# Rebalancing the preparation matmuls that PE interleaves with each chunk of the fused RWKV scan

A Trainium2 kernel in raw Bass, reviewed for correctness before it was run.

## The reference

~~~python
import jax
import jax.numpy as jnp
from jax import lax
import numpy as np
D_MODEL = 1024
BATCH = 1
SEQ = 1024
DEPTH = 2
DEC_BATCH = 8
DEC_SEQ = 16
PAST_LEN = 256
CHUNK = 64
QBLOCK = 128
RMS_EPS = 1e-6
NEG_BIG = -1e30
RWKV_HEADS = 8
RWKV_HEAD_DIM = 64
RWKV_WIDTH = RWKV_HEADS * RWKV_HEAD_DIM
DECAY_LORA = 64
AAA_LORA = 64
RWKV_SHIFT_WIDTH = 3 * RWKV_WIDTH + DECAY_LORA + AAA_LORA
GN_EPS = 64e-5
MLA_HEADS = 8
MLA_NOPE = 64
MLA_ROPE = 32
MLA_V = 64
MLA_Q_LORA = 384
MLA_KV_LORA = 256
MLA_WIDTH = MLA_HEADS * MLA_V
ROPE_THETA = 10000.0
SB_HEADS = 8
SB_HEAD_DIM = 64
SB_WIDTH = SB_HEADS * SB_HEAD_DIM
N_BRANCH = 3
IN_SIZES = (RWKV_SHIFT_WIDTH, RWKV_WIDTH, MLA_Q_LORA, MLA_KV_LORA, MLA_ROPE, MLA_WIDTH,
            SB_WIDTH, SB_WIDTH, SB_WIDTH, SB_WIDTH, N_BRANCH * D_MODEL)
D_IN = (RWKV_SHIFT_WIDTH + RWKV_WIDTH + MLA_Q_LORA + MLA_KV_LORA + MLA_ROPE + MLA_WIDTH
        + 4 * SB_WIDTH + N_BRANCH * D_MODEL)
RWKV_SIZES = (RWKV_WIDTH, RWKV_WIDTH, RWKV_WIDTH, DECAY_LORA, AAA_LORA)
kernel_name = "hybrid_rwkv7_mla_stickbreaking_stream_step"
def _split(x, sizes):
    return jnp.split(x, np.cumsum(sizes)[:-1].tolist(), axis=-1)
def rms_norm(x, g, eps=RMS_EPS):
    xf = x.astype(jnp.float32)
    return xf * lax.rsqrt(jnp.mean(xf * xf, axis=-1, keepdims=True) + eps) * g.astype(jnp.float32)
def rope(x, pos):
    half = MLA_ROPE // 2
    inv = ROPE_THETA ** (-jnp.arange(half, dtype=jnp.float32) / half)
    ang = pos.astype(jnp.float32)[..., None] * inv
    cos, sin = jnp.cos(ang), jnp.sin(ang)
    x1, x2 = x[..., :half], x[..., half:]
    return jnp.concatenate([x1 * cos - x2 * sin, x1 * sin + x2 * cos], axis=-1)
def sweep_queries(fn, q, q_pos):
    T = q.shape[1]
    if T <= QBLOCK or T % QBLOCK:
        return fn(q, q_pos)
    nb = T // QBLOCK
    qb = jnp.moveaxis(q.reshape(q.shape[0], nb, QBLOCK, *q.shape[2:]), 1, 0)
    pb = q_pos.reshape(nb, QBLOCK)
    ob = lax.map(lambda args: fn(args[0], args[1]), (qb, pb))
    return jnp.moveaxis(ob, 0, 1).reshape(q.shape[0], T, *ob.shape[3:])
def chunk_softmax_attn(q, k, v, q_pos, k_pos):
    s = jnp.einsum('bqhd,bshd->bhqs', q, k).astype(jnp.float32) * (q.shape[-1] ** -0.5)
    mask = (k_pos // CHUNK)[None, :] <= (q_pos // CHUNK)[:, None]
    p = jax.nn.softmax(jnp.where(mask, s, NEG_BIG), axis=-1)
    return jnp.einsum('bhqs,bshd->bqhd', p, v.astype(jnp.float32))
def stick_breaking_attn(q, k, v, q_pos, k_pos):
    z = jnp.einsum('bqhd,bshd->bhqs', q, k).astype(jnp.float32) * (q.shape[-1] ** -0.5)
    mask = k_pos[None, :] < q_pos[:, None]
    log_1mb = jnp.where(mask, jax.nn.log_sigmoid(-z), 0.0)
    suffix = lax.cumsum(log_1mb, axis=3, reverse=True) - log_1mb
    a = jnp.where(mask, jnp.exp(jax.nn.log_sigmoid(z) + suffix), 0.0)
    return jnp.einsum('bhqs,bshd->bqhd', a, v.astype(jnp.float32))
def rwkv7_branch(p_shift, past_shift, S0, P, l):
    B, T, _ = p_shift.shape
    H, N = RWKV_HEADS, RWKV_HEAD_DIM
    prev = jnp.concatenate([past_shift.astype(p_shift.dtype), p_shift[:, :-1]], axis=1)
    xs = p_shift + (prev - p_shift) * P['rwkv_mu'][l]
    r, k, v, wd, ad = _split(xs, RWKV_SIZES)
    w_log = -jax.nn.softplus(-(P['rwkv_w0'][l] + jnp.tanh(wd) @ P['rwkv_w_up'][l])) - 0.5
    a = jax.nn.sigmoid(P['rwkv_a0'][l] + ad @ P['rwkv_a_up'][l])
    hd = lambda t: t.astype(jnp.float32).reshape(B, T, H, N)
    r, k, v, a = hd(r), hd(k), hd(v), hd(a)
    decay = jnp.exp(-jnp.exp(hd(w_log)))
    kk = k * P['rwkv_k_k'][l].reshape(H, N)
    kk = kk / jnp.maximum(jnp.sqrt(jnp.sum(kk * kk, axis=-1, keepdims=True)), 1e-12)
    k = k * (1.0 + (a - 1.0) * P['rwkv_k_a'][l].reshape(H, N))
    def step(S, inp):
        r_t, w_t, k_t, v_t, kk_t, a_t = inp
        sa = jnp.einsum('bhij,bhj->bhi', S, -kk_t)
        S = (S * w_t[:, :, None, :] + sa[..., :, None] * (kk_t * a_t)[..., None, :]
             + v_t[..., :, None] * k_t[..., None, :])
        return S, jnp.einsum('bhij,bhj->bhi', S, r_t)
    S_fin, ys = lax.scan(step, S0.astype(jnp.float32),
                         tuple(jnp.moveaxis(t, 1, 0) for t in (r, decay, k, v, kk, a)))
    y = jnp.moveaxis(ys, 0, 1)
    mu = jnp.mean(y, axis=-1, keepdims=True)
    var = jnp.mean(jnp.square(y - mu), axis=-1, keepdims=True)
    y = ((y - mu) * lax.rsqrt(var + GN_EPS)).reshape(B, T, RWKV_WIDTH) * P['rwkv_gn_g'][l] + P['rwkv_gn_b'][l]
    bonus = jnp.sum(r * k * P['rwkv_r_k'][l].reshape(H, N), axis=-1, keepdims=True) * v
    return y + bonus.reshape(B, T, RWKV_WIDTH), S_fin, p_shift[:, -1:]
def mla_branch(cq_raw, ckv_raw, kr_raw, past_ckv, past_kr, q_pos, k_pos, P, l):
    B, T, _ = cq_raw.shape
    q = (rms_norm(cq_raw, P['mla_q_norm'][l]) @ P['mla_w_uq'][l]).reshape(B, T, MLA_HEADS, MLA_NOPE + MLA_ROPE)
    q_nope = rms_norm(q[..., :MLA_NOPE], P['mla_qn_nope'][l])
    q_rope = rope(rms_norm(q[..., MLA_NOPE:], P['mla_qn_rope'][l]), q_pos[:, None])
    c_kv = rms_norm(ckv_raw, P['mla_kv_norm'][l])
    k_rope = rope(rms_norm(kr_raw, P['mla_kn_rope'][l]), q_pos)
    ckv_all = jnp.concatenate([past_ckv, c_kv], axis=1)
    kr_all = jnp.concatenate([past_kr, k_rope], axis=1)
    S = ckv_all.shape[1]
    kv = (ckv_all @ P['mla_w_ukv'][l]).reshape(B, S, MLA_HEADS, MLA_NOPE + MLA_V)
    k_nope = rms_norm(kv[..., :MLA_NOPE], P['mla_kn_nope'][l])
    v = kv[..., MLA_NOPE:]
    k = jnp.concatenate([k_nope, jnp.broadcast_to(kr_all[:, :, None, :].astype(jnp.float32),
                                                  (B, S, MLA_HEADS, MLA_ROPE))], axis=-1)
    qf = jnp.concatenate([q_nope, q_rope], axis=-1)
    o = sweep_queries(lambda qb, pb: chunk_softmax_attn(qb, k, v, pb, k_pos), qf, q_pos)
    return o.reshape(B, T, MLA_WIDTH), c_kv, k_rope
def sb_branch(q_raw, k_raw, v_raw, past_k, past_v, q_pos, k_pos):
    B, T, _ = q_raw.shape
    q = q_raw.reshape(B, T, SB_HEADS, SB_HEAD_DIM)
    k_new = k_raw.reshape(B, T, SB_HEADS, SB_HEAD_DIM)
    v_new = v_raw.reshape(B, T, SB_HEADS, SB_HEAD_DIM)
    k_all = jnp.concatenate([past_k, k_new], axis=1)
    v_all = jnp.concatenate([past_v, v_new], axis=1)
    o = sweep_queries(lambda qb, pb: stick_breaking_attn(qb, k_all, v_all, pb, k_pos), q, q_pos)
    return o.reshape(B, T, SB_WIDTH), k_new, v_new
def layer(x, c, q_pos, past, P, l):
    S0, shift0, ckv0, kr0, k0, v0 = past
    past_len = ckv0.shape[1]
    k_pos = jnp.concatenate([jnp.arange(past_len, dtype=jnp.int32), q_pos])
    mod = jax.nn.silu(c.astype(jnp.float32)) @ P['w_ada'][l] + P['b_ada'][l]
    shift, scale, gate = jnp.split(mod[:, None, :], 3, axis=-1)
    h = rms_norm(x, P['norm_g'][l]) * (1.0 + scale) + shift
    proj = h @ P['w_in'][l]
    pr, zA, cq, ckv, kr, zB, sq, sk, sv, zC, gates = _split(proj, IN_SIZES)
    yA, S1, shift1 = rwkv7_branch(pr, shift0, S0, P, l)
    yB, ckv1, kr1 = mla_branch(cq, ckv, kr, ckv0, kr0, q_pos, k_pos, P, l)
    yC, k1, v1 = sb_branch(sq, sk, sv, k0, v0, q_pos, k_pos)
    gA, gB, gC = jnp.split(jax.nn.sigmoid(gates), 3, axis=-1)
    merged = (gA * ((yA * jax.nn.silu(zA)) @ P['w_br_rwkv'][l])
              + gB * ((yB * jax.nn.silu(zB)) @ P['w_br_mla'][l])
              + gC * ((yC * jax.nn.silu(zC)) @ P['w_br_sb'][l]))
    x = x + gate * (merged @ P['w_out'][l])
    return x, (S1, shift1, ckv1, kr1, k1, v1)
def trunk(x, c, q_pos, pasts, P):
    new = []
    for l in range(DEPTH):
        x, st = layer(x, c, q_pos, pasts[l], P, l)
        new.append(st)
    stacked = [jnp.stack([st[i] for st in new], axis=0) for i in range(6)]
    return x, stacked
def setup_inputs(seed: int = 0) -> dict:
    key = jax.random.key(seed)
    ks = iter(jax.random.split(key, 48))
    f32 = jnp.float32
    def nrm(shape, scale=1.0):
        return jax.random.normal(next(ks), shape, f32) * scale
    def gain(shape):
        return 1.0 + nrm(shape, 0.05)
    D, L = D_MODEL, DEPTH
    return {
        'x_prompt': nrm((BATCH, SEQ, D)),
        'x_sample': nrm((DEC_BATCH, DEC_SEQ, D)),
        'state_rwkv_wkv': nrm((L, DEC_BATCH, RWKV_HEADS, RWKV_HEAD_DIM, RWKV_HEAD_DIM), 0.5),
        'state_rwkv_shift': nrm((L, DEC_BATCH, 1, RWKV_SHIFT_WIDTH)),
        'cache_mla_ckv': nrm((L, DEC_BATCH, PAST_LEN, MLA_KV_LORA)),
        'cache_mla_krope': nrm((L, DEC_BATCH, PAST_LEN, MLA_ROPE)),
        'cache_sb_k': nrm((L, DEC_BATCH, PAST_LEN, SB_HEADS, SB_HEAD_DIM)),
        'cache_sb_v': nrm((L, DEC_BATCH, PAST_LEN, SB_HEADS, SB_HEAD_DIM)),
        'c_prompt': nrm((BATCH, D)),
        'c_sample': nrm((DEC_BATCH, D)),
        'w_ada': nrm((L, D, 3 * D), 0.5 * D ** -0.5),
        'b_ada': nrm((L, 3 * D), 0.02),
        'norm_g': gain((L, D)),
        'w_in': nrm((L, D, D_IN), D ** -0.5),
        'rwkv_mu': jax.random.uniform(next(ks), (L, RWKV_SHIFT_WIDTH), f32),
        'rwkv_w0': nrm((L, RWKV_WIDTH), 0.5),
        'rwkv_w_up': nrm((L, DECAY_LORA, RWKV_WIDTH), 0.5 * DECAY_LORA ** -0.5),
        'rwkv_a0': nrm((L, RWKV_WIDTH), 0.5),
        'rwkv_a_up': nrm((L, AAA_LORA, RWKV_WIDTH), 0.5 * AAA_LORA ** -0.5),
        'rwkv_k_k': 0.85 + nrm((L, RWKV_WIDTH), 0.05),
        'rwkv_k_a': gain((L, RWKV_WIDTH)),
        'rwkv_r_k': nrm((L, RWKV_WIDTH), 0.1),
        'rwkv_gn_g': gain((L, RWKV_WIDTH)),
        'rwkv_gn_b': nrm((L, RWKV_WIDTH), 0.02),
        'w_br_rwkv': nrm((L, RWKV_WIDTH, D), RWKV_WIDTH ** -0.5),
        'mla_q_norm': gain((L, MLA_Q_LORA)),
        'mla_w_uq': nrm((L, MLA_Q_LORA, MLA_HEADS * (MLA_NOPE + MLA_ROPE)), MLA_Q_LORA ** -0.5),
        'mla_kv_norm': gain((L, MLA_KV_LORA)),
        'mla_w_ukv': nrm((L, MLA_KV_LORA, MLA_HEADS * (MLA_NOPE + MLA_V)), MLA_KV_LORA ** -0.5),
        'mla_qn_nope': gain((L, MLA_NOPE)),
        'mla_qn_rope': gain((L, MLA_ROPE)),
        'mla_kn_nope': gain((L, MLA_NOPE)),
        'mla_kn_rope': gain((L, MLA_ROPE)),
        'w_br_mla': nrm((L, MLA_WIDTH, D), MLA_WIDTH ** -0.5),
        'w_br_sb': nrm((L, SB_WIDTH, D), SB_WIDTH ** -0.5),
        'w_out': nrm((L, D, D), D ** -0.5),
    }
def reference(x_prompt, x_sample, state_rwkv_wkv, state_rwkv_shift, cache_mla_ckv, cache_mla_krope,
              cache_sb_k, cache_sb_v, c_prompt, c_sample, w_ada, b_ada, norm_g, w_in, rwkv_mu, rwkv_w0,
              rwkv_w_up, rwkv_a0, rwkv_a_up, rwkv_k_k, rwkv_k_a, rwkv_r_k, rwkv_gn_g, rwkv_gn_b, w_br_rwkv,
              mla_q_norm, mla_w_uq, mla_kv_norm, mla_w_ukv, mla_qn_nope, mla_qn_rope, mla_kn_nope,
              mla_kn_rope, w_br_mla, w_br_sb, w_out):
    P = dict(w_ada=w_ada, b_ada=b_ada, norm_g=norm_g, w_in=w_in, rwkv_mu=rwkv_mu, rwkv_w0=rwkv_w0,
             rwkv_w_up=rwkv_w_up, rwkv_a0=rwkv_a0, rwkv_a_up=rwkv_a_up, rwkv_k_k=rwkv_k_k,
             rwkv_k_a=rwkv_k_a, rwkv_r_k=rwkv_r_k, rwkv_gn_g=rwkv_gn_g, rwkv_gn_b=rwkv_gn_b,
             w_br_rwkv=w_br_rwkv, mla_q_norm=mla_q_norm, mla_w_uq=mla_w_uq, mla_kv_norm=mla_kv_norm,
             mla_w_ukv=mla_w_ukv, mla_qn_nope=mla_qn_nope, mla_qn_rope=mla_qn_rope,
             mla_kn_nope=mla_kn_nope, mla_kn_rope=mla_kn_rope, w_br_mla=w_br_mla, w_br_sb=w_br_sb,
             w_out=w_out)
    Bp, Tp = x_prompt.shape[0], x_prompt.shape[1]
    Bs, Ts = x_sample.shape[0], x_sample.shape[1]
    past_len = cache_mla_ckv.shape[2]
    dt = x_prompt.dtype
    empty = (jnp.zeros((Bp, RWKV_HEADS, RWKV_HEAD_DIM, RWKV_HEAD_DIM), jnp.float32),
             jnp.zeros((Bp, 1, RWKV_SHIFT_WIDTH), dt),
             jnp.zeros((Bp, 0, MLA_KV_LORA), dt),
             jnp.zeros((Bp, 0, MLA_ROPE), dt),
             jnp.zeros((Bp, 0, SB_HEADS, SB_HEAD_DIM), dt),
             jnp.zeros((Bp, 0, SB_HEADS, SB_HEAD_DIM), dt))
    pos_p = jnp.arange(Tp, dtype=jnp.int32)
    y_prompt, st_p = trunk(x_prompt, c_prompt, pos_p, [empty] * DEPTH, P)
    wkv_p, shift_p, ckv_p, krope_p, sbk_p, sbv_p = st_p
    pasts_s = [(state_rwkv_wkv[l], state_rwkv_shift[l], cache_mla_ckv[l], cache_mla_krope[l],
                cache_sb_k[l], cache_sb_v[l]) for l in range(DEPTH)]
    pos_s = past_len + jnp.arange(Ts, dtype=jnp.int32)
    y_sample, st_s = trunk(x_sample, c_sample, pos_s, pasts_s, P)
    wkv_s, shift_s, ckv_s, krope_s, sbk_s, sbv_s = st_s
    return (y_prompt, y_sample, wkv_p, shift_p, ckv_p, krope_p, sbk_p, sbv_p,
            wkv_s, shift_s, ckv_s, krope_s, sbk_s, sbv_s)
_drawn_inputs = setup_inputs
def setup_inputs(seed=0):
    import zlib
    import numpy as np
    out = dict(_drawn_inputs(seed))
    spreads = {}
    factors = {'cache_mla_ckv': 3.894,
     'cache_mla_krope': 7.368,
     'cache_sb_k': 4.172,
     'rwkv_k_k': 3.707,
     'rwkv_gn_g': 7.599,
     'rwkv_gn_b': 8.0,
     'mla_q_norm': 8.0,
     'mla_w_uq': 4.059,
     'mla_qn_nope': 8.0,
     'mla_qn_rope': 8.0,
     'mla_kn_nope': 8.0}
    for name, (base, spread) in spreads.items():
        noise = np.random.default_rng([zlib.crc32(name.encode()), seed]).standard_normal(out[name].shape)
        drawn = base * np.exp(spread * noise) if base else spread * noise
        out[name] = jnp.asarray(drawn.astype(out[name].dtype))
    for name, factor in factors.items():
        out[name] = (out[name] * factor).astype(out[name].dtype)
    return out
~~~

## The kernel before

This version passed the check below.

Parts that the change does not touch are left out, as marked.

~~~python
from contextlib import ExitStack, contextmanager
from dataclasses import dataclass
import numpy as np
import concourse.bass as bass
from concourse import mybir
ALU = mybir.AluOpType
ACT = mybir.ActivationFunctionType
AX = mybir.AxisListType
F32 = mybir.dt.float32
P = 128
D = 1024
KD = D // P
L = 2
TP = 1024
NB = 8
TS = 16
PAST = 256
T = TP + NB * TS
NT = T // P
NPT = TP // P
TG = 384
NTG = T // TG
HP = 4
RW = 1664
W0 = 512
QL, KVL, RP = 384, 256, 32
QK = 96
SK = PAST + TS
LAYERS = L
NEG = -1e30
PADW = 1 + TP + NB * (TS + 1)
G_R, G_K, G_V, G_LORA, G_ZA, G_ZB, G_SQ, G_SK, G_ZC, G_GATE = 0, 4, 8, 12, 13, 17, 21, 25, 29, 33
G_SV = G_GATE + 3 * KD
NCH = G_SV + 4
ROWS = T + NB * PAST
NRT = ROWS // P
E_HALF = float(np.exp(-0.5))
CONST_WIDTHS = [("ident", P), ("blockones", P), ("block32", P), ("sbtake", P), ("sbpass", P),
# ... lines 39 to 42 left out
CONST_AT, CONST_COLS = {}, 0
# ... lines 44 to 46 left out
CONST_RESIDENT = CONST_AT["reset"][0]
# ... lines 48 to 93 left out
class Stages:
# ... lines 95 to 97 left out
    def stage(self, *names):
# ... lines 99 to 101 left out
        for n in names:
            sems.append(nc.alloc_semaphore(f"{n}_{self.k}", **({} if self.first is None else {"num": self.first + len(sems)})))
# ... lines 104 to 106 left out
        with ExitStack() as ctx:
            def sb(name, shape, dt=F32):
                return ctx.enter_context(nc.sbuf_tensor(f"{name}_{self.k}", shape, dt))
# ... lines 110 to 113 left out
        for s in sems:
            nc.release_semaphore(s)
def build(nc, A, O, only=None):
    with ExitStack() as ctx:
        def sbt(name, shape, dt=F32):
            return ctx.enter_context(nc.sbuf_tensor(name, shape, dt))
        S = Stages(nc)
        ps = ctx.enter_context(nc.psum_tensor("banks", [P, 8, 512], F32))
# ... lines 122 to 128 left out
        yg = nc.dram_tensor("y_gated", (3, HP, P, T), F32).ap()
        gates = nc.dram_tensor("gate_rows", (P, 2, D), F32).ap()
        zg = nc.dram_tensor("latent_gates", (HP, P, T), F32).ap()
        q_rope = nc.dram_tensor("query_rope", (2, P, T), F32).ap()
        x_copied = nc.alloc_semaphore("x_copied")
# ... lines 134 to 151 left out
def modulation(nc, S, A, l, ps, con, gates, x_state, hT):
    ident = con("ident")
    V, ACTE = nc.vector, nc.scalar
    NC, NG = 1 + NB, 3 * D // 512
# ... lines 156 to 159 left out
    with S.stage(*names) as (block, sb, (c_loaded, b_loaded, gates_stored, w0_loaded, w1_loaded, x0_loaded, x1_loaded, x2_loaded, tanh_done, silu_done, cT_ready, cT_copied,
# ... lines 161 to 164 left out
        X = sb("x_rows", [P, NT, D])
# ... lines 166 to 308 left out
def rwkv(nc, S, A, O, l, ps, con, hT, yg, zg):
    ident = con("ident")
    with ExitStack() as ctx:
        lora = ctx.enter_context(nc.sbuf_tensor("lora", [P, T], F32))
        def keep(name, shape):
            return ctx.enter_context(nc.sbuf_tensor(name, shape, F32))
        R = RwkvTiles(
            RW=[keep(f"a_r_and_w{i}", [P, NT, 6, 64]) for i in range(2)], WS=keep("w_sample", [P, P]), BK=keep("b_swapped_and_k", [P, 2, T]), vT=keep("v_transposed", [P, T]),
            bonus=[keep(f"bonus{i}", [P, T]) for i in range(2)], zs=[keep(f"silu_z{i}", [P, T]) for i in range(2)],
            pend=[keep(f"decay_of_chunk{i}", [P, TP // 64 + NB]) for i in range(2)], par=[keep(f"parameters{i}", [P, 14]) for i in range(2)],
            TM=keep("bk_and_vu_rows", [P, NT, 4, P]), SI=keep("scores_r", [P, NPT, 2, P]), SS=keep("scores_r_sample", [P, 2, 2 * P]),
            Z=keep("z_solved", [P, NT, P]), kT=keep("k_shifted", [P, T]), w=[keep(f"w_piece{i}", [P, KD, P]) for i in range(2)],
# ... lines 321 to 421 left out
def rwkv_solve(nc, S, A, l, ps, con, T_, h, nx):
# ... lines 423 to 425 left out
    TM, SI, SS, Z = T_.TM, T_.SI, T_.SS, T_.Z
    names = ("lower_ready", "rows_ready", "rows_copied", "scores_ready", "sc_masked", "masked", "akv_ready", "akv_copied", "power_ready", "power_copied",
             "e_ready", "e_added", "xg_ready", "xg_copied", "q_ready", "q_added", "w_rows", "w_ready", "w_copied", "scores_read", "first_loaded", "vec", "act_own")
    with S.stage(*names) as (block, sb, (lower_ready, rows_ready, rows_copied, scores_ready, sc_masked, masked, akv_ready, akv_copied, power_ready, power_copied,
                                         e_ready, e_added, xg_ready, xg_copied, q_ready, q_added, w_rows, w_ready, w_copied, scores_read, first_loaded, vec, act_own)):
        SC = [sb(f"scores_a{s}", [P, 2, 2 * P]) for s in range(2)]
        PW = [[sb(f"power1_{s}", [P, 2, 2 * P]) for s in range(2)], [sb("power2", [P, 2, 2 * P])] * 2, [sb("power4", [P, 2, 2 * P])] * 2]
        P8 = sb("power8", [P, 2, P])
        ET = [sb(f"inverseT{s}", [P, 2, P]) for s in range(2)]
        LO = [sb(f"off_diagonal{s}", [P, 2, P]) for s in range(2)]
        RH = [sb(f"rhs{s}", [P, 2, P]) for s in range(2)]
        XG = [sb(f"x_and_g{s}", [P, 2, 2, P]) for s in range(2)]
        Q = sb("q", [P, 2, P])
        WP = [sb(f"w_rows{s}", [P, P]) for s in range(2)]
# ... lines 440 to 494 left out
                    last = mm(ps[:, 3, 64 * hh:64 * hh + 64], SC[i % 2][:, hh, P:2 * P], TM[:, i, 2, 64 * hh:64 * hh + 64], start=True, stop=True)
                last.then_inc(akv_ready, 1)
            def power(i, n):
                for hh in range(2):
                    m, mt = PW[n][i % 2][:, hh, 0:P], PW[n][i % 2][:, hh, P:2 * P]
                    if n < 2:
                        mm(ps[:, step_bank(i), 2 * P * hh:2 * P * hh + P], mt, m, start=True, stop=True)
                        last = mm(ps[:, step_bank(i), 2 * P * hh + P:2 * P * hh + 2 * P], m, mt, start=True, stop=True)
                    else:
                        last = mm(ps[:, step_bank(i), P * hh:P * hh + P], mt, m, start=True, stop=True)
                last.then_inc(power_ready, 1)
            def inverse(i, k):
                for hh in range(2):
                    p = P8[:, hh, :] if k == 2 else PW[k + 1][i % 2][:, hh, 0:P]
                    last = mm(half(i, k)[:, hh, :], p, ET[i % 2][:, hh, :], start=True, stop=True)
                last.then_inc(e_ready, 1)
            def step(i, k):
                if not 0 <= i < NT:
                    return
                if k == 0:
                    pe.wait_ge(masked, i + 1)
                    if i >= 2:
                        pe.wait_ge(w_copied, i - 1)
                    power(i, 0)
                elif k <= 2:
                    pe.wait_ge(power_copied, 3 * i + k)
                    power(i, k)
                    if k == 2:
                        pe.wait_ge(e_added, 3 * i + 1)
                    inverse(i, k - 1)
                elif k == 3:
                    pe.wait_ge(power_copied, 3 * i + 3)
                    pe.wait_ge(e_added, 3 * i + 2)
                    inverse(i, 2)
                elif k == 4:
                    pe.wait_ge(e_added, 3 * i + 3)
                    pe.wait_ge(akv_copied, i + 1)
                    x = ps[:, step_bank(i), :].rearrange("p (k h n) -> p k h n", k=2, h=2)
                    for hh in range(2):
                        if i < NPT:
                            mm(x[:, 0, hh, :], LO[i % 2][:, hh, :], ET[i % 2][:, hh, :], start=True, stop=True)
                        last = mm(x[:, 1, hh, :], ET[i % 2][:, hh, :], RH[i % 2][:, hh, :], start=True, stop=True)
                    last.then_inc(xg_ready, 1)
                elif k <= 7:
                    if i == NPT:
                        return
                    if k == 5:
                        pe.wait_ge(xg_copied, i + 1)
                    else:
                        pe.wait_ge(q_added, 2 * i + k - 5)
                    for hh in range(2):
                        rhs = XG[i % 2][:, 1, hh, :] if k == 5 else Q[:, hh, :]
                        last = mm(half(i, k)[:, hh, :], XG[i % 2][:, 0, hh, :], rhs, start=True, stop=True)
                    last.then_inc(q_ready, 1)
                else:
                    pe.wait_ge(w_rows, i + 1)
                    pe.wait_ge(xg_copied, i + 1)
                    nc.tensor.transpose(ps[:, step_bank(i), 0:P], WP[i % 2][:, :], ident).then_inc(w_ready, 1)
            scores(0)
            rows(0)
            for i in range(NT + 1):
                step(i, 0)
                step(i - 1, 5)
                scores(i + 1)
                step(i, 1)
                step(i - 1, 6)
                akv(i)
                step(i, 2)
                step(i - 1, 7)
                step(i, 3)
                rows(i + 1)
                step(i - 1, 8)
                step(i, 4)
        @block.scalar
        def _(act):
            own = InOrder(act, act_own)
            copy = nc.scalar.activation
            def rows(i):
                if not 0 <= i < NT:
                    return
                act.wait_ge(rows_ready, i + 1)
                copy(RH[i % 2][:, :, 0:64], ps[:, 3, 0:P].rearrange("p (h n) -> p h n", h=2), ACT.Copy)
                if i < NPT:
                    copy(TM[64:P, i, 3, :], ps[64:P, 3, 3 * P:4 * P], ACT.Copy)
                copy(TM[:, i, 0:3, :].rearrange("p q n -> p (q n)"), ps[:, 3, P:4 * P], ACT.Copy).then_inc(rows_copied, 1)
            def power(i, n):
                if not 0 <= i < NT:
                    return
                act.wait_ge(power_ready, 3 * i + n + 1)
                src = ps[:, step_bank(i), :]
                if n < 2:
                    copy(PW[n + 1][0][:, :, :], src.rearrange("p (h n) -> p h n", h=2), ACT.Copy).then_inc(power_copied, 1)
                else:
                    copy(P8[:, :, :], src[:, 0:2 * P].rearrange("p (h n) -> p h n", h=2), ACT.Copy).then_inc(power_copied, 1)
            def akv(i):
                if not 0 <= i < NT:
                    return
                act.wait_ge(akv_ready, i + 1)
                copy(RH[i % 2][:, :, 64:P], ps[:, 3, 0:P].rearrange("p (h n) -> p h n", h=2), ACT.Copy).then_inc(akv_copied, 1)
            def x_and_g(i):
                if not 0 <= i < NT:
                    return
                act.wait_ge(xg_ready, i + 1)
                if i < NPT:
                    copy(XG[i % 2][:, :, :, :].rearrange("p k h n -> p (k h n)"), ps[:, step_bank(i), :], ACT.Copy).then_inc(xg_copied, 1)
                else:
                    copy(XG[i % 2][:, 1, :, :].rearrange("p h n -> p (h n)"), ps[:, step_bank(i), 2 * P:4 * P], ACT.Copy).then_inc(xg_copied, 1)
            def w(i):
                if not 0 <= i < NT:
                    return
                act.wait_ge(w_ready, i + 1)
                if i == NPT:
                    copy(WS[:, :], ps[:, step_bank(i), 0:P], ACT.Copy).then_inc(w_copied, 1)
                else:
                    copy(RW[:, i, 2:6:3, :], ps[:, step_bank(i), 0:P].rearrange("p (s n) -> p s n", s=2), ACT.Copy).then_inc(w_copied, 1)
            rows(0)
            for i in range(NT + 1):
                power(i, 0)
                power(i, 1)
                akv(i)
                power(i, 2)
                w(i - 1)
                x_and_g(i)
                rows(i + 1)
        @block.vector
        def _(dve):
            own = InOrder(dve, vec)
            def bc(m):
                return m.unsqueeze(1).broadcast_to([P, 2, m.shape[1]])
            def mask(i, k):
                if not 0 <= i < NT:
                    return
                s, kind = i % 2, "s" if i == NPT else "p"
                low = ps[:, 2, 0:2 * P].rearrange("p (h n) -> p h n", h=2)
                dn = con("dn_" + kind)
                if k == 0:
                    dve.wait_ge(scores_ready, i + 1)
                    if i >= 2:
                        dve.wait_ge(akv_ready, i - 1)
                    for hh in range(2):
                        split = lambda ap: ap.rearrange("p (q n) -> p q n", q=2)
                        ins = V.tensor_tensor(split(SC[s][:, hh, :]), split(ps[:, hh, :])[:, :, 0:P], split(con("mask_" + kind)), ALU.mult)
                    own(ins, sc_masked)
                elif k == 1:
                    if i == NPT:
                        V.tensor_tensor(SS[:, :, :].rearrange("p h (q n) -> p (h q) n", q=2), ps[:, 0:2, :].rearrange("p h (q n) -> p (h q) n", q=2)[:, :, P:2 * P],
                                        con("masi_s").unsqueeze(1).broadcast_to([P, 4, P]), ALU.mult).then_inc(scores_read, 1)
                    else:
                        for rows_, to, at in ((slice(0, 64), 0, 448), (slice(0, 64), 64, 128), (slice(64, P), 0, 192), (slice(64, P), 64, 384)):
                            tri = con("tri64")[rows_].unsqueeze(1).broadcast_to([64, 2, 64])
                            last = V.tensor_tensor(SI[rows_, i, :, to:to + 64], ps[rows_, 0:2, at:at + 64], tri, ALU.mult)
                        last.then_inc(scores_read, 1)
                elif k == 2:
                    if i >= 2:
                        dve.wait_ge(power_ready, 3 * (i - 2) + 1)
                    V.tensor_tensor(PW[0][s][:, :, 0:P], low, bc(dn[:, 0:P]), ALU.mult)
                elif k == 3:
                    if i >= 2:
                        dve.wait_ge(xg_ready, i - 1)
                    V.tensor_tensor(LO[s][:, :, :], low, bc(dn[:, P:2 * P]), ALU.mult)
                else:
                    own(V.tensor_tensor(PW[0][s][:, :, P:2 * P], SC[s][:, :, 0:P], bc(con("dt16")), ALU.mult))
                    own(V.tensor_tensor(ET[s][:, :, :], PW[0][s][:, :, P:2 * P], bc(ident), ALU.add), masked)
            def inverse(i, k):
                if not 0 <= i < NT:
                    return
                dve.wait_ge(e_ready, 3 * i + k + 1)
                own(V.tensor_tensor(ET[i % 2][:, :, :], ET[i % 2][:, :, :], half(i, k), ALU.add), e_added)
            def solved(i, k):
                if not 0 <= i < NT:
                    return
                if i == NPT:
                    if k == 7:
                        dve.wait_ge(xg_copied, i + 1)
                        V.tensor_copy(Z[:, i, :].rearrange("p (h n) -> p h n", h=2), XG[i % 2][:, 1, :, 64:P])
                        own(V.tensor_copy(WP[i % 2][:, :].rearrange("p (h n) -> p h n", h=2), XG[i % 2][:, 1, :, 0:64]), w_rows)
                    return
                dve.wait_ge(q_ready, 3 * i + k - 4)
                if k == 7:
                    V.tensor_tensor(Z[:, i, :].rearrange("p (h n) -> p h n", h=2), XG[i % 2][:, 1, :, 64:P], half(i, k)[:, :, 64:P], ALU.add)
                    own(V.tensor_tensor(WP[i % 2][:, :].rearrange("p (h n) -> p h n", h=2), XG[i % 2][:, 1, :, 0:64], half(i, k)[:, :, 0:64], ALU.add), w_rows)
                else:
                    own(V.tensor_tensor(Q[:, :, :], XG[i % 2][:, 1, :, :], half(i, k), ALU.add), q_added)
            for k in (0, 2, 3, 4, 1):
                mask(0, k)
            for i in range(NT + 1):
                solved(i - 1, 5)
                mask(i + 1, 0)
                inverse(i, 0)
                solved(i - 1, 6)
                inverse(i, 1)
                mask(i + 1, 2)
                mask(i + 1, 3)
                solved(i - 1, 7)
                inverse(i, 2)
                mask(i + 1, 4)
                mask(i + 1, 1)
FILL = [(kind, g) for kind in ("lw", "la", "k", "r", "ss", "v", "bs", "z") for g in range(NTG)]
FILL_AT = {u: n for n, u in enumerate(FILL)}
FILL_SIZE = [KD if kind in "zkrv" else 1 for kind, g in FILL]
FILL_LEAD, FILL_MID, FILL_END = 24, 1, 4
NCK = TP // 64
Y_GROUPS = ((NPT, NT), (0, 3), (3, 6), (6, NPT))
def fill_chunk(n):
    end = sum(FILL_SIZE[:n + 1]) - FILL_LEAD
    return -1 if end <= 0 else min(NCK, -(-end // (FILL_MID + FILL_END)) - 1)
GATE_FILL = [("g", n) for n in range(2 * NTG)]
GATE_LEAD, GATE_MID, GATE_END = 18, 1, 1
def gate_chunk(n):
    end = KD * (n + 1) - GATE_LEAD
    return -1 if end <= 0 else min(NCK, -(-end // (GATE_MID + GATE_END)) - 1)
def rwkv_fused(nc, S, A, O, l, ps, con, hT, yg, zg, R, h, nx):
    ident = con("ident")
    V, ACTE = nc.vector, nc.scalar
    MU, W0C, A0, KK, KA, RK, GG, GB, OMU, OKA = 0, 3, 4, 5, 6, 7, 8, 9, 10, 13
    scan, prep = h is not None, nx is not None
    names = ("w0_loaded", "w1_loaded", "par_done", "fill_ready", "free0", "free1", "summed", "exps_done",
             "z_sigmoid", "shifted", "squared", "maxed", "rooted", "prod_done", "r_done", "k_stored", "rv_stored",
             "state_out", "u_ready", "u_added", "y_ready", "y_copied", "s_ready", "s_scaled",
             "stat_in", "stat_out", "y_normed", "y_turned", "y_gated", "y_stored", "z_gated", "sd_made", "g_sigmoid", "g_made", "g_stored", "vec", "act_own")
    with S.stage(*names) as (block, sb, (w0_loaded, w1_loaded, par_done, fill_ready, free0, free1, summed, exps_done,
                                         z_sigmoid, shifted, squared, maxed, rooted, prod_done, r_done, k_stored, rv_stored,
                                         state_out, u_ready, u_added, y_ready, y_copied, s_ready, s_scaled,
                                         stat_in, stat_out, y_normed, y_turned, y_gated, y_stored, z_gated, sd_made, g_sigmoid, g_made, g_stored, vec, act_own)):
        free = (free0, free1)
        fills, chunk_of = (FILL, fill_chunk) if prep else (GATE_FILL, gate_chunk)
        lead, mid, end = (FILL_LEAD, FILL_MID, FILL_END) if prep else (GATE_LEAD, GATE_MID, GATE_END)
        behind = 5 if prep else 2
        w = R.w
        t = [sb(f"temp{j}", [P, T]) for j in range(3)]
        kT, rT, aT = R.kT, sb("r_shifted", [P, T]), sb("a_gate", [P, T])
        if prep:
            wl, sh = R.wl, R.sh
            raw = [sb(f"raw{j}", [P, T]) for j in range(2)]
            um = sb("mu_times_raw", [P, PADW])
            par, pend = R.par[nx % 2], R.pend[nx % 2]
            nRW, Bt, Kt, vT = R.RW[nx % 2], R.BK[:, 0, :], R.BK[:, 1, :], R.vT
            eb = sb("exp_of_sum", [P, T])
            raw_of = {"k": raw[0], "r": raw[1], "v": raw[0]}
            mu_of = {"r": 0, "k": 1, "v": 2}
        if scan:
            RW, TM, SI, SS, Z = R.RW[h % 2], R.TM, R.SI, R.SS, R.Z
            Y = Z
            ST = sb("state", [P, P])
            S0 = R.S0
            SN = R.S0
            SD = sb("state_decayed", [P, P])
            U = sb("u_rows_sample", [P, P])
            wide = [sb(f"by_sequence{i}", [P, NB, 64]) for i in range(4)]
            y0 = sb("y_from_state", [P, P])
            st = sb("statistics", [P, 2 * NT])
            sq = wide[0]
            out = kT
        def span(q):
            return slice(P * Y_GROUPS[q][0], P * Y_GROUPS[q][1])
        def cols(g):
            return slice(TG * g, TG * g + TG)
        def released(eng, kind, g):
            n = FILL_AT[kind, g]
            eng.wait_ge(free[n % 2], n // 2 + 1)
        @block.sync
        def _(sp):
            if prep:
                sp.wait_ge(fill_ready, FILL_AT["k", 2] + 1)
                sp.dma_start(w[0][:, :, :], A["w_cols"][l, G_V + nx]).then_inc(w0_loaded, 16)
                sp.wait_ge(fill_ready, FILL_AT["r", 2] + 1)
                sp.dma_start(w[1][:, :, :], A["w_cols"][l, G_ZA + nx]).then_inc(w1_loaded, 16)
                for kind in "krv":
                    released(sp, kind, 2)
                    done = k_stored if kind == "k" else rv_stored
                    sp.dma_start(O["shift_p"][l, 4 * mu_of[kind] + nx], raw_of[kind][:, TP - 1:TP]).then_inc(done, 16)
                    sp.dma_start(O["shift_s"][l, 4 * mu_of[kind] + nx], raw_of[kind][:, TP + TS - 1:T:TS],
                                 allow_slow_non_contiguous=True).then_inc(done, 16)
            if scan:
                sp.wait_ge(s_scaled, 2)
                sp.dma_start(O["wkv_s"][l, h], SN[:, :]).then_inc(state_out, 16)
                for q in range(3):
                    sp.wait_ge(y_gated, q + 1)
                    sp.dma_start(yg[0, h, :, span(q)], out[:, span(q)]).then_inc(y_stored, 16)
                    if q == 1 and not prep:
                        for i in range(2):
                            sp.wait_ge(g_made, NTG * (i + 1))
                            sp.dma_start(zg[i], t[i][:, :]).then_inc(g_stored, 16)
                sp.wait_ge(s_scaled, NCK + 2)
                for hh in range(2):
                    hc = slice(64 * hh, 64 * hh + 64)
                    sp.dma_start(O["wkv_p"][l, h, hc], ST[hc, hc]).then_inc(state_out, 16)
                sp.wait_ge(y_gated, 4)
                sp.dma_start(yg[0, h, :, span(3)], out[:, span(3)]).then_inc(y_stored, 16)
                sp.wait_ge(state_out, 48)
                sp.wait_ge(y_stored, 64)
                if not prep:
                    sp.wait_ge(g_stored, 32)
            if prep:
                sp.wait_ge(k_stored, 32)
                sp.wait_ge(rv_stored, 64)
        @block.gpsimd
        def _(pool):
            G = nc.gpsimd
            if scan:
                pool.wait_ge(z_sigmoid, 1)
                G.tensor_tensor(R.zs[h % 2][:, :], R.zs[h % 2][:, :], t[2][:, :], ALU.mult).then_inc(z_gated, 1)
            for n in range(NCK):
                if scan and n + 1 < NCK:
                    pool.wait_ge(s_scaled, n + 3)
                    G.tensor_tensor(SD[:, :], ST[:, :], R.pend[h % 2][:, n + 1:n + 2].broadcast_to([P, P]), ALU.mult).then_inc(sd_made, 1)
                if prep and n == 12:
                    pool.wait_ge(shifted, 3)
                    released(pool, "bs", 1)
                    released(pool, "bs", 2)
                    G.tensor_tensor(R.bonus[nx % 2][:, :], rT[:, :], vT[:, :], ALU.mult)
        @block.tensor
        def _(pe):
            mm = nc.tensor.matmul
            place = [0, 0]
            def fill(count):
                while count > 0 and place[0] < len(fills):
                    n, k = place
                    kind, g = fills[n]
                    c, dst = cols(g % NTG), ps[:, n % 2, 0:TG]
                    if k == 0:
                        if n >= 2 and prep:
                            pe.wait_ge(free[n % 2], n // 2)
                        elif n >= 2:
                            pe.wait_ge(g_made, n - 1)
                        if kind == "v" and g == 0:
                            pe.wait_ge(w0_loaded, 16)
                        if kind == "z" and g == 0:
                            pe.wait_ge(w1_loaded, 16)
                        if kind == "ss" and g == 0:
                            pe.wait_ge(squared, 1)
                        if kind == "bs" and g == 0:
                            pe.wait_ge(prod_done, 1)
                    if kind == "lw":
                        last = mm(dst, wl[0:64, :], R.lora[0:64, c], start=True, stop=True)
                    elif kind == "la":
                        last = mm(dst, wl[64:P, :], R.lora[64:P, c], start=True, stop=True)
                    elif kind in ("ss", "bs"):
                        last = mm(dst, con("blockones"), t[2][:, c], start=True, stop=True)
                    elif kind == "g":
                        last = mm(dst, w[g // NTG][:, k, :], hT[:, k, c], start=(k == 0), stop=(k == KD - 1))
                    else:
                        last = mm(dst, w[0 if kind in ("k", "v") else 1][:, k, :], hT[:, k, c], start=(k == 0), stop=(k == KD - 1))
                    count -= 1
                    place[1] += 1
                    if place[1] == (FILL_SIZE[n] if prep else KD):
                        last.then_inc(fill_ready, 1)
                        place[0], place[1] = n + 1, 0
            if not scan:
                fill(1000)
                return
            def turns(q, bank, at=0):
                for x, i in enumerate(range(*Y_GROUPS[q])):
                    last = nc.tensor.transpose(ps[:, bank, at + P * x:at + P * x + P], Y[:, i, :], ident)
                last.then_inc(y_turned, 1)
            i = NPT
            for hh in range(2):
                hc = slice(64 * hh, 64 * hh + 64)
                mm(ps[:, 4 + hh, :], R.WS[hc, :], S0[hc, :], start=True, stop=True)
                last = mm(ps[:, 6 + hh, :], rows_of(RW[hc], i, 3), S0[hc, :], start=True, stop=True)
            last.then_inc(u_ready, 1)
            fill(lead - 2 * behind)
            pe.wait_ge(u_added, 1)
            for hh in range(2):
                hc = slice(64 * hh, 64 * hh + 64)
                mm(ps[:, 2, hc], SS[:, hh, P:2 * P], TM[:, i, 2, hc], start=(hh == 0), stop=False, skip_group_check=True)
            for hh in range(2):
                hc = slice(64 * hh, 64 * hh + 64)
                last = mm(ps[:, 2, hc], SS[:, hh, 0:P], U[:, hc], start=False, stop=True, skip_group_check=True)
            last.then_inc(y_ready, 1)
            fill(behind)
            pe.wait_ge(u_added, 2)
            for hh in range(2):
                hc = slice(64 * hh, 64 * hh + 64)
                mm(ps[hc, 4, :], TM[:, i, 0, hc], wide[hh][:, :, :].rearrange("p b n -> p (b n)"), start=True, stop=False, skip_group_check=True)
                mm(ps[hc, 4, :], TM[:, i, 1, hc], wide[2 + hh][:, :, :].rearrange("p b n -> p (b n)"), start=False, stop=False, skip_group_check=True)
                last = mm(ps[hc, 4, :], ident[hc, hc], S0[hc, :], start=False, stop=True, skip_group_check=True)
            last.then_inc(s_ready, 1)
            fill(behind)
            for n in range(NCK):
                i, c = divmod(n, 2)
                pe.wait_ge(s_scaled, n + 2)
                ub = 4 + c - 2 * (i % 2)
                if i >= 2:
                    pe.wait_ge(y_copied, i - 1)
                mm(ps[:, ub, 0:P], rows_of(RW, i, 4 - 2 * c), ST[:, :], start=True, stop=True).then_inc(u_ready, 1)
                fill(mid)
                pe.wait_ge(u_added, n + 3)
                mm(ps[:, 6, 0:P], TM[:, i, c, :], TM[:, i, 2 + c, :], start=True, stop=True).then_inc(s_ready, 1)
                for hh in range(2):
                    hc = slice(64 * hh, 64 * hh + 64)
                    last = mm(ps[:, ub, hc], SI[:, i, hh, :], TM[:, i, 2 + c, hc], start=False, stop=True, skip_group_check=True)
                last.then_inc(y_ready, 1)
                fill(end)
                if n == 10:
                    pe.wait_ge(y_normed, 2)
                    turns(0, 7, 384)
                    turns(1, 7)
                if n == 14:
                    pe.wait_ge(y_normed, 3)
                    pe.wait_ge(y_gated, 2)
# ... lines 896 to 1111 left out
def latent_attention(nc, S, A, O, l, ps, con, hT, yg, zg, q_rope):
    ident = con("ident")
    V, mm = nc.vector, nc.tensor.matmul
    NL = QL + KVL + RP
    with ExitStack() as ctx:
        latT = ctx.enter_context(nc.sbuf_tensor("latentT", [P, 2, ROWS], F32))
        cqT = ctx.enter_context(nc.sbuf_tensor("cqT", [P, 3, T], F32))
# ... lines 1119 to 1121 left out
        with S.stage(*names) as (block, sb, (wa_loaded, wb_loaded, loaded, cached_loaded, wz0_loaded, wz1_loaded, wr_loaded, z_ready, z_sigmoid, z_made, z_stored0, z_stored1,
# ... lines 1123 to 1144 left out
            NR = len(rope)
# ... lines 1146 to 1318 left out
LA_UNITS = [("s", 0, 0), ("s", 0, 1)] + [("p", i, hh) for i in reversed(range(NPT)) for hh in range(2)]
LA_PREP = [("past", c) for c in range(NB)] + [("tile", i) for i in reversed(range(NT))]
LA_VALUES = [(NT + 4 * q, 4) for q in range(4)] + [(6, 3), (3, 3), (0, 3)]
LA_VALUE_STEPS = (3, 5, 7, 9, 11, 14, len(LA_UNITS) + 1)
LA_SPLIT = 5 * P
def latent_pairs(nc, S, A, O, l, ps, con, latT, cqT, yg, zg, q_rope):
# ... lines 1325 to 1327 left out
    NU, NK = len(LA_UNITS), PAST + P
    units = [(h, *unit) for h in range(HP) for unit in LA_UNITS]
    U = len(units)
# ... lines 1331 to 1344 left out
    START = sum(f[3] < 0 for f in fills)
# ... lines 1346 to 1374 left out
    with S.stage(*names) as (block, sb, (once_loaded, w0_loaded, w1_loaded, qa_loaded, qb_loaded, gate0_loaded, gate1_loaded,
# ... lines 1376 to 1380 left out
        K = [sb(f"keysT{hh}", [QK, ROWS]) for hh in range(2)]
        Q = [sb(f"queriesT{hh}", [QK, T]) for hh in range(2)]
        VR = sb("values", [P, NRT, P])
        QS = [sb(f"queries_by_sequence{hh}", [QK, NB, 32]) for hh in range(2)]
        E = [sb(f"exponentials{i}", [P, TP]) for i in range(3)]
        ET = sb("exponentialsT", [P, 4, 2, 4, P])
# ... lines 1387 to 1391 left out
        OT = sb("mla_outT", [P, T])
        ZS = [sb(f"mla_gate{i}", [P, T]) for i in range(2)]
# ... lines 1394 to 1726 left out
SB_FILL_STEPS = [u for u in range(2 + 2 * NPT) if u % 3 != 2]
SB_UNITS = [("s", 0, 0), ("s", 0, 1)] + [("p", i, hh) for i in range(NPT) for hh in range(2)]
SB_UNITS_LAST = SB_UNITS[:2] + [("p", i, hh) for i in reversed(range(NPT)) for hh in range(2)]
def stick_breaking(nc, S, A, O, l, ps, con, hT, yg):
    ident = con("ident")
    V, Copy, mm = nc.vector, ACT.Copy, nc.tensor.matmul
    NU, NK = len(SB_UNITS), PAST + P
    OUT, FB = 6, 7
# ... lines 1735 to 1762 left out
    with S.stage(*names) as (block, sb, (w0_loaded, w1_loaded, w2_loaded, kc_loaded, vc_loaded, fill_ready, free4, free5, free7, zeroed, spread,
# ... lines 1764 to 1768 left out
        Q = [sb(f"sb_queriesT{i}", [P, T]) for i in range(2)]
        K = [sb(f"sb_keysT{i}", [P, T]) for i in range(2)]
        VR = [sb(f"sb_values{i}", [P, NT, P]) for i in range(2)]
        ZS = [sb(f"sb_gate{i}", [P, T]) for i in range(2)]
        OT = [sb(f"sb_outT{i}", [P, T]) for i in range(2)]
        zraw = sb("sb_gate_raw", [P, T])
        QS = sb("sb_queries_by_sequence", [P, NB, 32])
        KC = sb("sb_cached_keysT", [P, NB * PAST])
        VC = sb("sb_cached_values", [P, NB * PAST // P, P])
        B = [sb(f"take{i}", [P, TP]) for i in range(3)]
        G = [sb(f"pass{i}", [P, TP]) for i in range(3)]
        left = sb("left", [P, TP + 1])
        WT = sb("weightsT", [P, 4, 2, 4, P])
# ... lines 1782 to 2059 left out
def merge(nc, S, A, l, ps, con, hT, yg, gates, x_tile):
    V = nc.vector
    names = ("y0_loaded", "y1_loaded", "y2_loaded", "w0_loaded", "w1_loaded", "products", "gate_read", "product_read", "piece_done",
             "w_out_loaded", "gate_loaded", "x0_moved", "x1_moved", "x2_moved", "updates", "update_read", "added")
    with S.stage(*names) as (block, sb, (y0_loaded, y1_loaded, y2_loaded, w0_loaded, w1_loaded, products, gate_read, product_read, piece_done,
                                         w_out_loaded, gate_loaded, x0_moved, x1_moved, x2_moved, updates, update_read, added)):
        M = sb("mergedT", [P, KD, T])
        Y = [sb(f"y_branch{b}", [P, HP, T]) for b in range(2)]
# ... lines 2068 to 2077 left out
        NU = len(units)
# ... lines 2079 to 2165 left out
def lay_out(i):
# ... lines 2167 to 2192 left out
    two = lambda x, n: np.tile(x, (1, n))
# ... lines 2194 to 2207 left out
OUT_SHAPES = {
# ... lines 2209 to 2225 left out
def kernel(**inputs):
# ... lines 2227 to 2230 left out
    A = {n: nc.dram_tensor("in_" + n, v.shape, F32, kind="ExternalInput").ap() for n, v in arrays.items()}
    O = {n: nc.dram_tensor("out_" + n, s, F32, kind="ExternalOutput").ap() for n, s in OUT_SHAPES.items()}
# ... lines 2233 to 2236 left out
~~~

## The change

While one head pair runs its sequential chunk scan, PE also issues the preparation matmuls of the next head pair in the gaps. The change moves two of the five fill matmuls per chunk from the slot after the output matmuls to the slot where PE waits for the U update. The total per chunk stays at five, so `fill_chunk` still assigns every unit to the same chunk and the consumers keep their schedule. The aim is to use the `u_added` wait better and to shorten the tail between a state update and the next chunk.

~~~diff
--- before.py
+++ after.py
@@ -691,9 +691,9 @@
                 mask(i + 1, 1)
 FILL = [(kind, g) for kind in ("lw", "la", "k", "r", "ss", "v", "bs", "z") for g in range(NTG)]
 FILL_AT = {u: n for n, u in enumerate(FILL)}
 FILL_SIZE = [KD if kind in "zkrv" else 1 for kind, g in FILL]
-FILL_LEAD, FILL_MID, FILL_END = 24, 1, 4
+FILL_LEAD, FILL_MID, FILL_END = 24, 3, 2
 NCK = TP // 64
 Y_GROUPS = ((NPT, NT), (0, 3), (3, 6), (6, NPT))
 def fill_chunk(n):
     end = sum(FILL_SIZE[:n + 1]) - FILL_LEAD
~~~

## The check

The check is the build for the chip, then a run in the instruction-level simulator with its race detector on. The run must end, and the outputs must be finite and agree with the reference within bounds. The ways it can end:

A. it passes
B. a data race: two accesses to the same memory (SBUF, PSUM or DRAM) that nothing orders, a PSUM bank conflict among them
C. a semaphore race: a wait that different increments can meet, or an increment or clear that is not ordered with a wait and can change what the wait sees
D. deadlock or hang: instructions wait on each other for ever, whether the build finds the cycle, the simulator stops, or the run times out
E. NaN or inf turns up in an output or on the way
F. wrong values: finite, but they differ from the reference by more than the check allows
G. a read of memory that was never written or still holds another tile's data, or an access out of bounds
H. the build refuses the kernel: no space, an operand or instruction that the hardware rules do not allow, or a check of the builder such as low-precision accumulation
I. the chip stops the program with an error

## The review, before the run

Only `FILL_LEAD, FILL_MID, FILL_END` changes. `fill_chunk` uses only the sum `FILL_MID + FILL_END`, which is 5 before and after. The lead is still 24 and `behind` is still 5, so the sample part is untouched. The pass with `scan` false uses `fill(1000)` and the last pass uses the `GATE_*` constants, so neither changes. Only passes with both `scan` and `prep` are affected.

**Checked and found safe**
- PSUM: fills write `ps[:, n % 2, 0:TG]`, banks 0 and 1. The chunk's U and Y use banks 2 to 5, the state uses bank 6 and the visible turns use bank 7. Moving fills cannot clear an open accumulation group in another bank.
- Order of fills on PE is the same, so `fill_ready` counts, the reloads of `w[0]` and `w[1]`, and the `released` counts keep their meaning.
- Shapes, dtypes, initialised reads, SBUF space and arithmetic are unchanged.

**Waits inside the fills that move from the end slot to the mid slot**

The mid slot comes after `u_ready`. It comes before `pe.wait_ge(u_added, n + 3)` and before the chunk's `s_ready` and `y_ready`. A fill that blocks there holds back the state product of its own chunk. In the end slot it would not.

Cumulative counts minus 24, with five per chunk and positions 1 to 3 now mid:
- r0 starts in chunk 1 at position 2 and needs k1, which ended in the lead. Safe.
- r2 starts in chunk 4 at position 3 and needs r0, which ended in chunk 2. Safe.
- v1 starts in chunk 8 at position 2 and needs ss2 from chunk 6. Safe.
- z2 starts in chunk 15 at position 2 and needs z0 from chunk 13. Safe.
- bs0 is in chunk 11 at position 3 and needs v1 (chunk 9) and `prod_done`. The producer of `prod_done` is not shown; if it runs late in chunk 11, this blocks too.
- ss0, ss1 and ss2 are one matmul each, at counts 31, 32 and 33. They are chunk 6, positions 1, 2 and 3. Before, only ss0 was mid; now all three are.

ss1 (n = 13) needs r2, which ended in chunk 5. That is fine if chunk 5's fills are drained before chunk 6's state step.

ss2 (n = 14) executes `pe.wait_ge(free[n % 2], n // 2)`, which is `free0 >= 7`. The seventh release of `free0` is ss0 (n = 12), issued two matmuls earlier in the same mid slot. So a consumer must drain ss0 while PE is still in the mid slot of chunk 6.

The consumer loops are among the lines left out. `fill_chunk` gives all three ss units chunk 6 and does not distinguish mid from end. The natural consumer order per chunk is the U add, the state update, then the fills of that chunk, so that the recurrence is served first. The names `maxed` and `rooted` suggest that VectorE drains the ss units.

With that order, VectorE raises `u_added` to 9 and then waits for `s_ready >= 8`, chunk 6's state product. PE issues that product only after ss2, and ss2 waits for VectorE to drain ss0. Neither moves. In the old split ss2 ran after `s_ready` and `y_ready`, so the same wait was harmless.

The cycle is absent only if ss0 is drained before VectorE's `s_ready` wait, or by an engine that does not depend on chunk 6's later products. The first placement would make the state update wait for fills that finish in the end slot, so it is unlikely.

A race is unlikely because every moved access keeps its semaphore wait. Wrong values would need a changed order of writes, and there is none.

The place that deserves the least trust is the `free[n % 2]` wait for ss2 inside `fill(mid)` of chunk 6, with `prod_done` for bs0 in chunk 11 second.

A 0.27, B 0.03, C 0.02, D 0.64, E 0.01, F 0.01, G 0.01, H 0.01, I 0.00.

Forecast: D.

## The result

The version deadlocked.

~~~text
DeadlockException: Deadlock detected!
simulate(): machine quiescent with 32 timeline(s) still parked — deadlock:
  core 0 I-19851: parked on SemWait { wait: SyncWait { sync_type: semaphore, id: 106, ant_name: Some("free1_6"), wait_mode: sem_ge_imm, wait_value: Some(9), wait_reg: None }, receive_overhead_ns: 0 }
  core 0 I-2182: parked on SemWait { wait: SyncWait { sync_type: semaphore, id: 124, ant_name: Some("s_scaled_6"), wait_mode: sem_ge_imm, wait_value: Some(9), wait_reg: None }, receive_overhead_ns: 35 }
  core 0 I-2184: parked on DeviceAcquire { device: Engine { engine: Pool, component: WAIT_STAGE }, role: OTHER, parts: DeviceParts { mask: 65535, mode: 0 } }
  core 0 I-2186: parked on DeviceAcquire { device: Engine { engine: Pool, component: WAIT_STAGE }, role: OTHER, parts: DeviceParts { mask: 65535, mode: 0 } }
  core 0 I-2188: parked on DeviceAcquire { device: Engine { engine: Pool, component: WAIT_STAGE }, role: OTHER, parts: DeviceParts { mask: 65535, mode: 0 } }
  core 0 I-2190: parked on DeviceAcquire { device: Engine { engine: Pool, component: WAIT_STAGE }, role: OTHER, parts: DeviceParts { mask: 65535, mode: 0 } }
  core 0 I-2192: parked on DeviceAcquire { device: Engine { engine: Pool, component: WAIT_STAGE }, role: OTHER, parts: DeviceParts { mask: 65535, mode: 0 } }
  core 0 I-2194: parked on DeviceAcquire { device: Engine { engine: Pool, component: WAIT_STAGE }, role: OTHER, parts: DeviceParts { mask: 65535, mode: 0 } }
  core 0 I-2197: parked on DeviceAcquire { device: Engine { engine: Pool, component: WAIT_STAGE }, role: OTHER, parts: DeviceParts { mask: 65535, mode: 0 } }
  core 0 I-2332: parked on DeviceAcquire { device: Engine { engine: PE, component: WAIT_STAGE }, role: OTHER, parts: DeviceParts { mask: 65535, mode: 0 } }
  core 0 I-2332: parked on SemWait { wait: SyncWait { sync_type: semaphore, id: 105, ant_name: Some("free0_6"), wait_mode: sem_ge_imm, wait_value: Some(7), wait_reg: None }, receive_overhead_ns: 29 }
  core 0 I-2334: parked on DeviceAcquire { device: Engine { engine: PE, component: WAIT_STAGE }, role: OTHER, parts: DeviceParts { mask: 65535, mode: 0 } }
  core 0 I-2335: parked on DeviceAcquire { device: Engine { engine: PE, component: WAIT_STAGE }, role: OTHER, parts: DeviceParts { mask: 65535, mode: 0 } }
  core 0 I-2336: parked on DeviceAcquire { device: Engine { engine: PE, component: WAIT_STAGE }, role: OTHER, parts: DeviceParts { mask: 65535, mode: 0 } }
  core 0 I-2338: parked on DeviceAcquire { device: Engine { engine: PE, component: WAIT_STAGE }, role: OTHER, parts: DeviceParts { mask: 65535, mode: 0 } }
[cut]
~~~

## Why

The cause is `FILL_LEAD, FILL_MID, FILL_END = 24, 3, 2`. Two fill matmuls per chunk move ahead of that chunk's state and output products. In chunk 6 this puts a wait on PE that can only be met after at least one of those products.

**The fill count.** `FILL` has three units of each kind, so lw is 0–2, la 3–5, k 6–8, r 9–11, ss 12–14 and v 15–17. The sizes up to the end of r are 3 + 3 + 24 + 24 = 54 matmuls. Of these, 24 are issued in the lead and 30 in chunks 0 to 5 at five each. So ss0, ss1 and ss2, one matmul each, are positions 1, 2 and 3 of chunk 6. With `FILL_MID` 3 all three are in `fill(mid)`. With 1, only ss0 is.

**The wait.** At n = 14 (ss2) PE runs `pe.wait_ge(free[n % 2], n // 2)`, which is `free0 >= 7`. The tool prints that wait for I-2332, on `free0_6` with value 7, parked at the PE engine. Unit n on bank 0 is release n // 2 + 1, as `released` shows, so the seventh release of `free0` is ss0, n = 12. It was issued two matmuls earlier in the same slot.

**Confirmation of the chunk.** `s_scaled_6` is awaited at 9. In the Pool loop `pool.wait_ge(s_scaled, n + 3)` gives n = 6, and the listed instructions that follow I-2182 are queued on Pool. The ninth `s_scaled` is the one PE needs to start chunk 7. `free1_6` at 9 is the release of v2 (n = 17). It matches `released(sp, kind, 2)` for v and is only downstream.

**Waiter and holder in code order.** On PE, chunk 6 runs in this order: `u_ready`, then `fill(mid)` with the ss2 wait, then `pe.wait_ge(u_added, n + 3)`, then the product that raises `s_ready`, then the one that raises `y_ready`. The release of ss0 is in a consumer loop that is left out. PE waits for that release. Everything PE owes from earlier chunks is issued before this point, so the consumer must depend on something PE has still to issue. The version that passed narrows this down: with `FILL_MID` 1, PE made the same wait before ss2, but after chunk 6's `s_ready` and `y_ready` products, and the wait was harmless. So the consumer cannot need ss2 or anything PE issues after it. It must depend on one or both of those products, directly or through another engine.

**Repair.** No repair is shown. The smallest one is to restore `FILL_LEAD, FILL_MID, FILL_END = 24, 1, 4`. That is the earlier text, which passed the check. It cures the fault by putting the ss2 wait after the products instead of silencing the check.

A split of 2 and 3 would also put ss2 in the end slot, and bs0, position 3 of chunk 11, with it. It is not run, and it still moves one fill per chunk to the mid slot. `fill_chunk` needs no edit for either, since it uses only the sum.

**Not settled.** The message is cut, so the parked consumer is not visible. It is open which engine drains ss0 and on which product of chunk 6 it waits. Whether bs0's `prod_done` wait would also stop PE in chunk 11 is not run.

## On a chip

A chip would very likely hang as well. The PE wait on `free0` is an ordinary semaphore wait that nothing can meet, and the Trainium skill page "Debugging Trainium Hangs" lists an unsatisfiable set of waits among the causes of kernel hangs. No hardware run is shown.

## The review in hindsight

The review was right. The deciding step was to expand the fills into position numbers and then read the wait of each moved fill: "ss2 (n = 14) executes `pe.wait_ge(free[n % 2], n // 2)`, which is `free0 >= 7`". The tool printed that semaphore with that value on PE. The review also saw that `fill_chunk` uses only the sum, so the consumers' schedule could not follow the move.

It named VectorE as the engine that drains ss0, on the strength of the names `maxed` and `rooted`. The cut message does not confirm that. The argument does not need it: any consumer that depends on the later products of chunk 6 closes the same ring. The second doubtful place, `prod_done` for bs0, remains untested because PE stops in chunk 6.

## What to carry to other kernels

When filler work moves earlier in an in-order engine's stream, list every wait that moves with it. For each one, find the release that meets it and ask whether that release depends on a product the same engine issues later. Expand the units into positions with real counts: short units that share two banks can put a bank's write, its drain and its reuse into one slot. A schedule function that sees only a total will not show that the split has changed.
